# A change to a kernel

A Trainium2 kernel in Tile. Each change is traced through the code before it is run; then its result is given, and at the end why.

## The reference

~~~python
import numpy as np
def setup_inputs():
    m, k, n = 4096, 4096, 4096
    return {
        "a": np.random.randn(m, k).astype(np.float32),
        "b": np.random.randn(k, n).astype(np.float32),
        "alpha": np.float32(0.01),
    }
def reference(a: np.ndarray, b: np.ndarray, alpha: np.float32) -> np.ndarray:
    x = np.matmul(a, b)
    return np.where(x > 0, x, alpha * x)
import numpy as _np_drawn
_drawn = setup_inputs
def setup_inputs():
    _np_drawn.random.seed(242238721)
    return _drawn()
~~~

## The kernel

This version passes the check below.

~~~python
from contextlib import ExitStack
import concourse.bass as bass
import concourse.tile as tile
from concourse import mybir
from concourse._compat import with_exitstack
from concourse.masks import make_identity
P = 128
DT = mybir.dt.float16
BF16 = mybir.dt.bfloat16
FP32 = mybir.dt.float32
U32 = mybir.dt.uint32
SQUARE = mybir.ActivationFunctionType.Square
I32 = mybir.dt.int32
ADD = mybir.AluOpType.add
SUB = mybir.AluOpType.subtract
MULT = mybir.AluOpType.mult
MAX = mybir.AluOpType.max
MIN = mybir.AluOpType.min
LE = mybir.AluOpType.is_le
GE = mybir.AluOpType.is_ge
X = mybir.AxisListType.X
XY = mybir.AxisListType.XY
KC = 8
KW = KC * P
KU = 4
RUNS = [2, 1]
NT = 512
MT = 4
RM = MT * P
TURNS = [[0], [0, 1], [1, 2, 3], [2, 3]]
CACHED = 2
EVEN = 4.0
GREATEST = 1e7
LEAST = 1.0
@with_exitstack
def kernel_body(
    ctx: ExitStack,
    tc: tile.TileContext,
    a: bass.AP,
    b: bass.AP,
    alpha,
    out: bass.AP,
):
    nc = tc.nc
    M, K = a.shape
    K2, N = b.shape
    assert K == K2 == KU * KW
    alpha = float(alpha)
    G = M // (2 * RM)
    J = N // (2 * NT)
    small_pool = ctx.enter_context(tc.tile_pool(name="small", bufs=1))
    a_pool = ctx.enter_context(tc.tile_pool(name="ablk", bufs=2))
    x_pool = ctx.enter_context(tc.tile_pool(name="x", bufs=3))
    b_pool = ctx.enter_context(tc.tile_pool(name="bblk", bufs=2))
    a16_pool = ctx.enter_context(tc.tile_pool(name="a16", bufs=3))
    c_pool = ctx.enter_context(tc.tile_pool(name="c", bufs=2))
    dram_pool = ctx.enter_context(tc.tile_pool(name="kept", bufs=1, space=bass.MemoryType.DRAM))
    psum_pool = ctx.enter_context(tc.tile_pool(name="psum", bufs=1, space=bass.MemoryType.PSUM))
    ident = small_pool.tile([P, P], DT, name="ident")
    make_identity(nc, ident)
    ctx.enter_context(tc.manual_schedule())
    w = small_pool.tile([P, NT], DT, name="w")
    nc.vector.memset(w, 0.0)
    x = small_pool.tile([P, 8], FP32, name="x")
    nc.vector.memset(x, 0.0)
    b_two = [x_pool.tile([P, KC // 2, 2 * NT], FP32, name="b_in", tag="x") for _ in range(2)]
    b_in = [b_two[c // 4][:, c % 4, :] for c in range(KC)]
    a_in = x_pool.tile([P, MT, KW], FP32, name="a_in", tag="x")
    per = KC // RUNS[0]
    src = b[:per * P, :2 * NT].rearrange("(p c) n -> p c n", p=P)
    half = per * P // 2
    nc.sync.dma_start(a_in[:, 0, :half], a[:P, :half])
    nc.scalar.dma_start(a_in[:, 0, half:2 * half], a[:P, half:2 * half])
    nc.scalar.dma_start(b_in[0][:, :NT], src[:, 0, :NT])
    nc.sync.dma_start(b_in[0][:, NT:], src[:, 0, NT:])
    nc.scalar.activation(x, x, SQUARE)
    wp = psum_pool.tile([P, NT], FP32, name="wp", tag="ps3")
    for _ in range(11):
        nc.tensor.matmul(wp, w[:, :P], w, start=True, stop=True)
    at = {}
    bt = {}
    def new_a(g, h, u):
        if (g, h, u) not in at:
            tag = f"a{h + 1}{u // 2 + 1}"
            at[g, h, u] = a_pool.tile([P, KC // 2, RM, 2], DT, name=tag, tag=tag)
        return at[g, h, u]
    def new_b(j, u, nt):
        if (j, u, nt) not in bt:
            tag = f"b{u // 2 + 1}{nt + 1}"
            bt[j, u, nt] = b_pool.tile([P, KC, NT], DT, name=tag, tag=tag)
        return bt[j, u, nt]
    def load_a(row, k0, kw, tiles, to, dt=DT):
        kc = kw // P
        held = []
        def fetch():
            a16 = a16_pool.tile([P, 4 * tiles, kw // 4], dt, name="a16")
            for q in range(4):
                src = a[row:row + tiles * P, k0 + q * kw // 4:k0 + (q + 1) * kw // 4]
                nc.gpsimd.dma_start(a16[32 * q:32 * q + 32], src.rearrange("(g i) w -> i g w", i=32))
            held.append(a16)
        def turn(t0=0, t1=tiles):
            parts = to(t0, t1)
            n = kc // 2 // len(parts)
            src = (held[0][:, 4 * t0:4 * t1, :].rearrange("p g w -> p (g w)").bitcast(U32)
                   .rearrange("p (g j c) -> p g c j", j=32, c=kc // 2))
            for i, part in enumerate(parts):
                nc.vector.transpose(
                    part.rearrange("p c m e -> p c (m e)").bitcast(U32)
                    .rearrange("p c (g i) -> p g c i", i=32),
                    src[:, :, i * n:(i + 1) * n, :],
                )
        return fetch, turn
    def pieces_a(g, h, u, urgent=False):
        if u >= 2 or g:
            return [whole_half(g, h, mt, u // 2) for mt in range(MT) if u % 2 == 0]
        tiles = 2 * RUNS[u]
        kw = KW // RUNS[u]
        def piece(mt, tiles, r):
            def to(t0, t1):
                rows = slice((mt + t0) * P, (mt + t1) * P)
                return [new_a(g, h, u)[:, r * kw // P // 2:(r + 1) * kw // P // 2, rows, :]]
            row = ((g * 2 + h) * MT + mt) * P
            return load_a(row, u * KW + r * kw, kw, tiles, to)
        pieces = [piece(mt, tiles, r) for mt in range(0, MT, tiles) for r in range(RUNS[u])]
        if urgent:
            pieces[:1] = [piece(mt, 2, 0) for mt in range(0, MT, 2)]
        return pieces
    def whole_half(g, h, mt, half):
        def to(t0, t1):
            rows = slice((mt + t0) * P, (mt + t1) * P)
            return [new_a(g, h, 2 * half + k)[:, :, rows, :] for k in range(2)]
        return load_a(((g * 2 + h) * MT + mt) * P, half * 2 * KW, 2 * KW, 1, to)
    def rows_of(mat, u, c, wide, whole):
        if u >= 2 or whole:
            per = 2 * KC
            k0 = u // 2 * 2 * KW
            c += u % 2 * KC
        else:
            per = KC // RUNS[u]
            k0 = u * KW + c // per * per * P
        return mat[k0:k0 + per * P, :].rearrange("(p c) n -> p c n", p=P)[:, c % per:c % per + wide, :]
    def b_rows(j, u, c, wide, nt=None, whole=False):
        n0 = j * 2 * NT + (nt or 0) * NT
        return rows_of(b[:, n0:n0 + (2 * NT if nt is None else NT)], u, c, wide, whole)
    def load_b(j, u, c, wide, nt):
        nc.gpsimd.dma_start(new_b(j, u, nt)[:, c:c + wide, :], b_rows(j, u, c, wide, nt))
    def place(g, h, mt, j, nt):
        row = ((g * 2 + h) * MT + mt) * P
        col = (j * 2 + nt) * NT
        return out[row:row + P, col:col + NT]
    def plain(t):
        return t.rearrange("p c m e -> p (c m e)").rearrange("p (c m) -> p c m", c=KC)
    def a_cols(t, c, mt, is_plain=False):
        rows = slice(mt * P, (mt + 1) * P)
        return plain(t)[:, c, rows] if is_plain else t[:, c // 2, rows, c % 2]
    def new_bank(i):
        return psum_pool.tile([P, NT], FP32, name="ps", tag=f"ps{i}")
    stats = small_pool.tile([P, 3, 2, 16], FP32, name="stats")
    nc.gpsimd.memset(stats[:, 0], 0.0)
    nc.gpsimd.memset(stats[:, 1], 3e38)
    nc.gpsimd.memset(stats[:, 2], 0.0)
    class Measure:
        def __init__(self, which, parts, pairs, room=None):
            self.which, self.parts, self.pairs, self.room = which, parts, pairs, room
            self.held = []
        def place(self, n):
            if self.room is not None:
                return self.room[:, n]
            return a16_pool.tile([P, 2048], BF16, name="sq", tag="a16")
        def square(self, n):
            to = self.place(n)
            nc.scalar.activation(to, self.parts[n], SQUARE)
            self.held.append(to)
        def begin(self):
            for n in range(3):
                self.square(n)
        def end(self):
            total, *more = self.held
            nc.vector.tensor_add(total, total, more[0])
            self.square(3)
            nc.vector.tensor_add(total, total, more[1])
            nc.vector.tensor_add(total, total, self.held[3])
            fold(self.which, total, self.place(2), self.pairs)
    class MeasureApart(Measure):
        def load(self):
            self.loaded = [self.fetch(n) for n in range(3)]
        def fetch(self, n):
            to = self.place(n)
            half, nt, jb = self.parts
            nc.gpsimd.dma_start(
                to.bitcast(DT).rearrange("p (c n) -> p c n", n=NT),
                b_rows(jb, 2 * half + n // 2, n % 2 * 4, 4, nt))
            return to
        def square(self, n):
            to = self.loaded[n] if n < 3 else self.fetch(n)
            nc.scalar.activation(to, to.bitcast(DT), SQUARE)
            self.held.append(to)
    def fold(which, total, turned, pairs, weight=1.0):
        n = 1024
        nc.vector.tensor_add(total[:, :n], total[:, :n], total[:, n:2 * n])
        if not pairs:
            n = 512
            nc.vector.tensor_add(total[:, :n], total[:, :n], total[:, n:2 * n])
        nc.vector.transpose(turned[:, :n].bitcast(U32), total[:, :n].bitcast(U32))
        r = small_pool.tile([P, 16], FP32, name="r")
        if pairs:
            nc.vector.tensor_reduce(r, turned[:, :n].rearrange("p (b k) -> p b k", k=64), axis=X, op=ADD)
        else:
            nc.vector.tensor_reduce(
                r.rearrange("p (b e) -> p b e", e=2),
                turned[:, :n].rearrange("p (b k e) -> p b e k", k=32, e=2), axis=X, op=ADD)
        if weight != 1.0:
            nc.vector.tensor_scalar(r, r, weight, None, op0=MULT)
        for n, op in enumerate((MAX, MIN, ADD)):
            nc.vector.tensor_tensor(stats[:, n, which], stats[:, n, which], r, op)
    class MeasureFirst(Measure):
        def end(self):
            for pairs, n in ((False, 0), (True, 2)):
                if n:
                    self.square(3)
                total = self.held[n]
                nc.vector.tensor_add(total, total, self.held[n + 1])
                fold(self.which, total, self.held[n + 1], pairs, 2.0)
    def halves(t):
        t = t.rearrange("p x y -> p (x y)") if len(t.shape) == 3 else t.rearrange("p c m e -> p (c m e)")
        return [t[:, :2048], t[:, 2048:]]
    def mm(ps, h, u, mt, nt, c, first, last):
        nc.tensor.matmul(
            ps, a_cols(at[0, h, u], c, mt, (h, u) == (0, 0)), bt[0, u, nt][:, c, :],
            start=first, stop=last,
        )
    steps = [
        (t // 2, t % 2, u, i == 0, i == len(turn) - 1)
        for t, turn in enumerate(TURNS)
        for i, u in enumerate(turn)
    ]
    fetches = []
    turns = []
    new = []
    seen = {0}
    for i, (_, h, u, _, _) in enumerate(steps):
        made = pieces_a(0, h, u, i == 1) if i else []
        more = []
        if u not in seen:
            more = [lambda u=u, c=c, nt=nt: load_b(0, u, c, 2, nt)
                    for c in range(0, KC, 2) for nt in range(2)]
        seen.add(u)
        new.append(bool(more))
        fetches.append([fetch for fetch, _ in made] + more)
        turns.append([turn for _, turn in made])
    part = {}
    stores = []
    def leaky(t):
        nc.vector.scalar_tensor_tensor(t, t, alpha, t, op0=MULT, op1=MAX if alpha <= 1 else MIN)
    def spill(t, h, mt, banks):
        for nt in range(2):
            kept = part[h][:, mt, nt * NT:(nt + 1) * NT]
            if t == 0:
                if nt:
                    nc.vector.tensor_copy(kept, banks[mt, nt])
                else:
                    nc.scalar.copy(kept, banks[mt, nt])
            else:
                nc.vector.tensor_add(kept, banks[mt, nt], kept)
        if t:
            kept = part[h][:, mt, :]
            leaky(kept)
            row = (h * MT + mt) * P
            if h == 0:
                nc.sync.dma_start(out[row:row + P, :2 * NT], kept)
            else:
                stores.append((out[row:row + P, :2 * NT], kept))
    runs = RUNS[0]
    rw = per * P
    a_rounded = a_pool.tile([P, MT, KW], DT, name="a_rounded", tag="a22")
    order = [("b", 0), ("a", 0, 0, 1), ("a", 1, 0, 1), ("a", 2, 0, 1), ("a", 3, 0, 1)]
    order += [("b", 1), ("b", 2), ("a", 0, 1, 2), ("b", 3), ("a", 2, 1, 1), ("a", 3, 1, 1)]
    order += [("b", c) for c in range(4, KC)]
    for what, i, *more in order:
        if what == "a":
            r, tiles = more
            k = slice(r * rw, (r + 1) * rw)
            src = a[i * P:(i + tiles) * P, k].rearrange("(t p) k -> p t k", p=P)
            if (i, r) != (0, 0):
                nc.sync.dma_start(a_in[:, i:i + tiles, k], src)
        elif i:
            nc.sync.dma_start(b_in[i], b_rows(0, 0, i, 1)[:, 0, :])
    a0 = new_a(0, 0, 0)
    both = []
    def round_a(i, r, tiles):
        k = slice(r * rw, (r + 1) * rw)
        nc.vector.tensor_copy(a_rounded[:, i:i + tiles, k], a_in[:, i:i + tiles, k])
    def turn_a(i, r, tiles):
        k = slice(r * rw, (r + 1) * rw)
        shared = r and tiles == 1
        if shared and i == MT - 1:
            turned = both.pop()
        else:
            tag = "ps7" if r else f"ps{4 + i}"
            turned = psum_pool.tile([P, per, 2 if r else 1, P], DT, name="turned", tag=tag)
        if shared and i < MT - 1:
            both.append(turned)
        cols = a_rounded[:, :, k].rearrange("m t (p c) -> m t c p", c=per)
        for t in range(tiles):
            slot = i - (MT - 2) if shared else t
            for c in range(per):
                nc.tensor.transpose(turned[:, c, slot, :], cols[:, i + t, c, :], ident)
        if both:
            return
        first = MT - 2 if shared else i
        to = plain(a0)[:, r * per:(r + 1) * per, first * P:(i + tiles) * P]
        turned = turned.rearrange("p c t m -> p c (t m)")
        copy = nc.vector.tensor_copy if r else nc.scalar.copy
        copy(to, turned)
    def round_b(i):
        for nt, copy in ((0, nc.scalar.copy), (1, nc.vector.tensor_copy)):
            copy(new_b(0, 0, nt)[:, i, :], b_in[i][:, nt * NT:(nt + 1) * NT])
    there = {"a": [], "b": []}
    waiting = []
    late = []
    banks = {}
    open_bank = {"late": False}
    def mm0(mt, c, nt, stop=False):
        if (mt, nt) == (MT - 1, 1) and not open_bank["late"]:
            late.append(c)
            return
        started = (mt, nt) in banks
        if not started:
            banks[mt, nt] = new_bank(2 * mt + nt)
        mm(banks[mt, nt], 0, 0, mt, nt, c, not started, stop)
    def work(keep=0):
        now = waiting[:len(waiting) - keep]
        del waiting[:len(now)]
        for nt in range(2):
            for mt, c in now:
                mm0(mt, c, nt)
    def ahead(n):
        return next(m for m in range(len(order) - n) if order[n + 1 + m][0] == "b")
    round_a(*order[1][1:])
    for n, (what, i, *more) in enumerate(order):
        if what == "a":
            r, tiles = more
            if n > 1:
                round_a(i, r, tiles)
            turn_a(i, r, tiles)
            work(2 if r and ahead(n) else 0)
            there["a"] += [(i + t, r) for t in range(tiles)]
            waiting += [(i + t, c) for t in range(tiles) for c in there["b"] if c // per == r]
        else:
            round_b(i)
            work()
            there["b"].append(i)
            waiting += [(mt, i) for mt, r in there["a"] if i // per == r]
            if n < len(order) - 1:
                work(2 if ahead(n) else 1)
        if (what, i) == ("b", 3):
            nc.gpsimd.tensor_copy(x[:, :1], new_b(0, 0, 0)[:, 3, :1])
        if (what, i) == ("a", MT - 1) and more[0]:
            open_bank["late"] = True
            for c in late:
                mm0(MT - 1, c, 1)
    room = x_pool.tile([P, 4, KC // 2 * RM], BF16, name="room", tag="x")
    part[0] = x_pool.tile([P, MT, 2 * NT], FP32, name="part", tag="x")
    for fetch in fetches[1]:
        fetch()
    for nt in range(2):
        for mt, c in waiting:
            mm0(mt, c, nt, stop=c == KC - 1)
    turns[1][0](0, 1)
    for mt in range(MT):
        spill(0, 0, mt, banks)
        if mt == 0:
            turns[1][0](1, 2)
    turns[1][1]()
    turns[1][2]()
    for fetch in fetches[2]:
        fetch()
    for i in range(1, len(steps)):
        t, h, u, first, last = steps[i]
        head = 0 if not new[i] else KC // 2 if last else KC
        groups = [([(mt, c) for c in range(head) for mt in range(MT)], None)]
        if i == 1:
            head = KC // RUNS[u]
            groups = [([(mt, c) for mt in range(MT) for c in range(head)], None)]
        groups += [([(mt, c) for c in range(head, KC)], mt if last else None) for mt in range(MT)]
        following = turns[i + 1] if i + 1 < len(steps) else []
        where = [0, 3] if len(following) < 4 else range(4)
        if i > 1 and i + 1 < len(steps):
            for fetch in fetches[i + 1]:
                fetch()
        if i == 5:
            for u, nt in ((u, nt) for u in range(2) for nt in range(2)):
                for c in range(0, KC, 4):
                    load_b(1, u, c, 4, nt)
        t, h, u, first, last = steps[i]
        if first:
            banks = {(mt, nt): new_bank(2 * mt + nt) for mt in range(MT) for nt in range(2)}
            if h not in part:
                part[h] = x_pool.tile([P, MT, 2 * NT], FP32, name="part", tag="x")
        for g, (todo, leaves) in enumerate(groups):
            for mt, c in todo:
                for nt in range(2):
                    mm(banks[mt, nt], h, u, mt, nt, c, first and c == 0, last and c == KC - 1)
            for piece, turn in enumerate(following):
                if where[piece] == g:
                    turn()
            if leaves is not None:
                spill(t, h, leaves, banks)
        if i == 5:
            first_measure = Measure(0, halves(at[0, 1, 0]) + halves(at[0, 1, 1]), True, room)
            first_measure.begin()
        if i == 6:
            first_measure.end()
    kept = dram_pool.tile([2, KU * KW, NT], DT, name="kept")
    regions = [(0, j) for j in range(1, J)]
    regions += [(g, j) for g in range(1, G) for j in ([2, 0, 3, 1] if g == 2 else [2, 0, 1, 3])]
    def fetch_b(i, quads):
        if i >= len(regions):
            return
        for half, nt in quads:
            for u in (2 * half, 2 * half + 1):
                fetch_unit(i, u, nt)
    def fetch_unit(i, u, nt):
        g, j = regions[i]
        half = u // 2
        t = b_pool.tile([P, KC, NT], DT, name="b", tag=f"b{half + 1}{nt + 1}")
        have_b[i, u, nt] = t
        if g and j == CACHED:
            nc.sync.dma_start(t, rows_of(kept[nt], u, 0, KC, True))
        else:
            for c in range(0, KC, 4):
                nc.gpsimd.dma_start(t[:, c:c + 4, :], b_rows(j, u, c, 4, nt, g > 0))
            if j == CACHED:
                wide = KC // (RUNS + [1, 1])[u]
                for c in range(0, KC, wide):
                    nc.sync.dma_start(rows_of(kept[nt], u, c, wide, False), t[:, c:c + wide, :])
    have_b = {(0, u, nt): bt[1, u, nt] for u in range(2) for nt in range(2)}
    s = {}
    first_a = at[0, 0, 0]
    def flat(t):
        if t is first_a:
            return plain(t).rearrange("p (c e) m -> p c m e", e=2)
        return t.rearrange("p c m e -> p (c m e)")
    def like(t, other):
        return t if other is first_a else t.rearrange("p c m e -> p (c m e)")
    def a_sum(to, x0, x1, op):
        if x0 is first_a or x1 is first_a:
            f = lambda t: flat(t) if t is first_a else t
        else:
            f = flat
        nc.vector.tensor_tensor(f(to), f(x0), f(x1), op)
    def new_s(g, name):
        t = x_pool.tile([P, 2, KC // 2, RM, 2], DT, name=name, tag="x")
        for k in range(2):
            s[g, name, k] = t[:, k]
        return t
    def sum_a(g, name):
        blk = lambda h, half, k: at[g, h, 2 * half + k]
        if name != "s3" and (g, name, 0) not in s:
            new_s(g, name)
        for k in range(2):
            if name == "s1":
                a_sum(s[g, "s1", k], blk(1, 0, k), blk(1, 1, k), ADD)
            elif name == "s2":
                a_sum(s[g, "s2", k], s[g, "s1", k], blk(0, 0, k), SUB)
            elif name == "s3":
                s[g, "s3", k] = blk(1, 0, k)
                a_sum(s[g, "s3", k], blk(0, 0, k), blk(1, 0, k), SUB)
            else:
                a_sum(s[g, "s4", k], blk(0, 1, k), s[g, "s2", k], SUB)
    def operand(g, name, k):
        if name[0] == "s":
            return s[g, name, k]
        return at[g, int(name[1]) - 1, 2 * (int(name[2]) - 1) + k]
    def b_sum(to, x0, x1, op):
        f = lambda t: t.rearrange("p c n -> p (c n)")
        nc.vector.tensor_tensor(f(to), f(x0), f(x1), op)
    def measure(i, which, x, y, jb=None, room=None):
        if jb is not None:
            return MeasureApart(which, (x, y, jb), False)
        if which:
            tiles = [have_b[i, 2 * x + k, y] for k in range(2)]
        else:
            tiles = [at[regions[i][0], x, 2 * y + k] for k in range(2)]
        parts = halves(tiles[0]) + halves(tiles[1])
        if tiles[0] is first_a:
            return MeasureFirst(which, parts, None)
        return Measure(which, parts, not which, room)
    def judge():
        ends = small_pool.tile([P, 3, 2], FP32, name="ends")
        for n, op in enumerate((MAX, MIN, ADD)):
            nc.vector.tensor_reduce(ends[:, n], stats[:, n], axis=X, op=op)
        lines = dram_pool.tile([P, 6], FP32, name="lines")
        nc.sync.dma_start(lines, ends.rearrange("p n w -> p (n w)"))
        line = a16_pool.tile([1, P * 6], FP32, name="line", tag="a16")
        nc.sync.dma_start(line, lines.rearrange("p k -> (p k)").rearrange("(o k) -> o k", o=1))
        by = line.rearrange("o (p n w) -> o n w p", n=3, w=2)
        most, least, total, ok, more = (
            small_pool.tile([1, 2], FP32, name=name) for name in ("most", "least", "total", "ok", "more"))
        for t, n, op in ((most, 0, MAX), (least, 1, MIN), (total, 2, ADD)):
            nc.vector.tensor_reduce(t, by[:, n], axis=X, op=op)
        nc.vector.tensor_scalar(more, least, EVEN, None, op0=MULT)
        nc.vector.tensor_tensor(ok, most, more, LE)
        for t, limit, op in ((most, GREATEST, LE), (least, LEAST, GE), (total, 1e30, LE)):
            nc.vector.tensor_scalar(more, t, limit, None, op0=op)
            nc.vector.tensor_tensor(ok, ok, more, MULT)
        good = small_pool.tile([1, 1], I32, name="good")
        nc.vector.tensor_tensor(good, ok[:, :1], ok[:, 1:], MULT)
        return good
    A11, A12, A22 = (0, 0, 0), (0, 0, 1), (0, 1, 1)
    B11, B12, B21, B22 = ((1, half, nt) for half in range(2) for nt in range(2))
    MEASURED = {
        (0, 1): (None, [A11], B12, B11), (0, 2): (B21, [B22, A22], B12, A12),
        (1, 2): (None, [A11], None, None), (1, 0): (B21, [B22, A12], None, None),
        (1, 1): (B21, [B22, A22], None, None),
        (2, 2): (None, [A11], None, None), (2, 0): (A12, [B11 + (0,)], None, None),
        (2, 3): (B21, [B22, A22], None, None),
        (3, 2): (None, [A11], None, None), (3, 0): (A12, [A22], None, None),
        (3, 1): (B12 + (0,), [B11 + (1,)], None, None), (3, 3): (B12 + (1,), [B11 + (3,)], None, None),
    }
    PRODUCTS = [("a11", 0, 0), ("a12", 1, 0), ("s2", 0, 0), ("s3", 0, 1), ("s1", 0, 0), ("a22", 1, 0), ("s4", 1, 1)]
    HALF = NT // 2
    kept_s = dram_pool.tile([4, P, KC * HALF], DT, name="kept_s")
    side = 0
    def quarter_a(t):
        return t.rearrange("p (c m e) -> p c m e", m=HALF, e=2)
    def rooms(i):
        two = [b_pool.tile([P, 2, KC * HALF], DT, name="q", tag="b12") for _ in range(2)]
        three = [a16_pool.tile([P, KC * HALF], DT, name="sq4", tag="a16") for _ in range(3)]
        tq = {2: two[0][:, 0], 1: two[0][:, 1], 4: two[1][:, 0]}
        sq = {1: three[0], 2: three[1], 3: three[2], 4: two[1][:, 1]}
        return tq, sq
    def quarters_b(i):
        return {(k, n): have_b[i, 2 + k, 1][:, :, n * HALF:(n + 1) * HALF] for k in range(2) for n in range(2)}
    def quarters_s4(g):
        return {(h, k): s[g, "s4", k][:, :, h * HALF:(h + 1) * HALF, :] for h in range(2) for k in range(2)}
    def sums_b(i, tq):
        y = quarters_b(i)
        f = lambda n: tq[n].rearrange("p (c n) -> p c n", n=HALF)
        tt = nc.vector.tensor_tensor
        tt(y[0, 1], y[1, 1], y[0, 1], SUB)
        tt(f(2), y[0, 1], y[0, 0], ADD)
        tt(f(1), y[1, 1], f(2), SUB)
        tt(f(4), y[1, 0], f(2), SUB)
    def sums_s4(g, sq):
        x = {key: q.rearrange("p c m e -> p c (m e)") for key, q in quarters_s4(g).items()}
        f = lambda n: sq[n].rearrange("p (c m) -> p c m", m=2 * HALF)
        tt = nc.vector.tensor_tensor
        tt(f(1), x[1, 0], x[1, 1], ADD)
        tt(f(2), f(1), x[0, 0], SUB)
        tt(f(3), x[0, 0], x[1, 0], SUB)
        tt(f(4), x[0, 1], f(2), SUB)
        for n in range(4):
            nc.sync.dma_start(kept_s[n], sq[n + 1])
    def next_a(g, h, half):
        made = [p for k in range(2) for p in pieces_a(g, h, 2 * half + k)]
        return made
    for i, (g, j) in enumerate(regions):
        final = i == len(regions) - 1
        turning = i + 1 < len(regions) and regions[i + 1][0] != g
        B = lambda half, nt, k: have_b[i, 2 * half + k, nt]
        ybank = 0 if i % 2 == 0 else 4
        zbank = 4 - ybank
        def product(n, banks, first):
            name, half, nt = PRODUCTS[n]
            todo = [(k, c) for k in range(2) for c in range(KC)]
            order = [(mt, k, c) for k, c in todo for mt in range(MT)]
            if final and n == 6:
                order = [(mt, k, c) for mt in range(MT) for k, c in todo]
            for mt, k, c in order:
                t = operand(g, name, k)
                nc.tensor.matmul(
                    banks[mt], a_cols(t, c, mt, t is first_a), B(half, nt, k)[:, c, :],
                    start=first and (k, c) == (0, 0), stop=(k, c) == (1, KC - 1), skip_group_check=not first,
                )
        def new_c(side):
            pairs = [c_pool.tile([P, 2, NT], FP32, name="c", tag=f"c{side}") for _ in range(2)]
            return pairs, [pairs[mt // 2][:, mt % 2, :] for mt in range(MT)]
        def keep(banks, side):
            _, kept = new_c(side)
            for mt in range(MT):
                nc.scalar.copy(kept[mt], banks[mt])
            return kept
        def quarters_product(i, y, acc, other, tq, sq):
            pairs, kept = new_c(side)
            block = lambda r, n: pairs[r][:, :, n * HALF:(n + 1) * HALF]
            b = quarters_b(i)
            x = quarters_s4(g)
            f = lambda n: tq[n].rearrange("p (c n) -> p c n", n=HALF)
            into = lambda bank: [bank[:, m * HALF:(m + 1) * HALF] for m in range(2)]
            onto = lambda r, n: [y[2 * r + m][:, n * HALF:(n + 1) * HALF] for m in range(2)]
            pair = lambda bank: bank.rearrange("p (m n) -> p m n", m=2)
            def part(xq, yq, to, first=False):
                for c in range(KC):
                    for m in range(2):
                        rows = slice(m * P, (m + 1) * P)
                        nc.tensor.matmul(
                            to[m], xq[:, c // 2, rows, c % 2], yq[:, c, :],
                            start=first and (c, m) == (0, 0), stop=c == KC - 1, skip_group_check=True,
                        )
            part(x[0, 1], b[1, 0], onto(0, 0))
            part(x[0, 0], b[0, 0], into(acc), True)
            nc.scalar.copy(block(0, 0), pair(acc))
            part(quarter_a(sq[4]), b[1, 1], onto(0, 1))
            part(quarter_a(sq[2]), f(2), into(acc))
            nc.scalar.copy(block(0, 1), pair(acc))
            part(quarter_a(sq[1]), f(1), into(other), True)
            nc.vector.tensor_add(block(0, 1), pair(other), block(0, 1))
            part(quarter_a(sq[3]), b[0, 1], into(acc))
            for n in (1, 0):
                nc.scalar.copy(block(1, n), pair(acc))
            nc.vector.tensor_add(block(1, 1), pair(other), block(1, 1))
            part(x[1, 1], f(4), onto(1, 0))
            for mt in range(MT):
                nc.vector.tensor_add(kept[mt], y[mt], kept[mt])
            return kept
        def add(acc, banks):
            for mt in range(MT):
                nc.vector.tensor_add(acc[mt], banks[mt], acc[mt])
        def leave(acc, h, nt):
            for mt in range(MT):
                leaky(acc[mt])
                nc.sync.dma_start(place(g, h, mt, j, nt), acc[mt])
        if i == 0:
            for u, nt in ((2, 0), (2, 1), (3, 0), (3, 1)):
                fetch_unit(0, u, nt)
            for to, kept_part in stores:
                nc.gpsimd.dma_start(to, kept_part)
            sum_a(g, "s1")
            sum_a(g, "s2")
        coming = {}
        if turning:
            for h in range(2):
                for half in range(2):
                    coming[h, half] = next_a(g + 1, h, half)
        def fetch_a(h, half, some=slice(None)):
            if turning:
                for fetch, turn in coming[h, half][some]:
                    fetch()
                    turn()
        y = [new_bank(ybank + mt) for mt in range(MT)]
        z = [new_bank(zbank + mt) for mt in range(MT)]
        middle, late_ones, fifth, sixth = MEASURED.get((g, j), (None, [], None, None))
        middle = middle and measure(i, *middle)
        late_ones = [measure(i, *x) for x in late_ones]
        first_of_group = i == 0 or regions[i - 1][0] != g
        in_quarters = g > 0 and not turning and not final
        a_later = turning and g > 0
        middle_apart = isinstance(middle, MeasureApart)
        if middle_apart:
            middle.load()
        product(0, y, True)
        if middle and not middle_apart:
            middle.begin()
        u1 = keep(y, side)
        if middle_apart:
            middle.begin()
        for k in range(2):
            b_sum(B(0, 1, k), B(1, 1, k), B(0, 1, k), SUB)
            b_sum(B(0, 0, k), B(0, 1, k), B(0, 0, k), ADD)
        if middle and not middle_apart:
            middle.end()
        if not a_later:
            fetch_a(0, 0)
        product(1, z, True)
        add(u1, z)
        if first_of_group:
            sum_a(g, "s3")
        leave(u1, 0, 0)
        for k in range(2):
            b_sum(B(1, 0, k), B(1, 0, k), B(0, 0, k), SUB)
        if middle_apart:
            middle.end()
        apart = late_ones and isinstance(late_ones[0], MeasureApart)
        if apart:
            late_ones[0].load()
        fetch_a(0, 0 if a_later else 1)
        product(2, y, False)
        if late_ones:
            late_ones[0].begin()
        u2 = keep(y, 1 - side)
        for k in range(2):
            b_sum(B(0, 0, k), B(1, 1, k), B(0, 0, k), SUB)
        if first_of_group:
            sum_a(g, "s4")
        if late_ones and not apart:
            late_ones[0].end()
        if a_later:
            fetch_a(0, 1)
        z = [new_bank(zbank + mt) for mt in range(MT)]
        product(3, z, True)
        v = keep(z, side)
        if not in_quarters:
            fetch_b(i + 1, [(0, 1)])
        fetch_a(1, 0)
        if apart:
            late_ones[0].end()
        for m in late_ones[1:]:
            m.begin()
            m.end()
        if in_quarters:
            tq, sq = rooms(i)
            if first_of_group:
                sums_s4(g, sq)
                sums_b(i, tq)
        product(4, y, False)
        a21 = None
        if turning:
            new_s(g + 1, "s1")
            t = new_s(g + 1, "s2").rearrange("p k c m e -> p (k c m e)").bitcast(BF16)
            a21 = measure(i + 1, 0, 1, 0, None, t.rearrange("p (n w) -> p n w", n=4))
            a21.begin()
        add(v, y)
        leave(v, 1, 1)
        if in_quarters and not first_of_group:
            for n in (4, 2, 1, 3):
                nc.sync.dma_start(sq[n], kept_s[n - 1])
            sums_b(i, tq)
        if a21:
            a21.end()
        if fifth:
            fifth = measure(i + 1, *fifth)
            fifth.begin()
            fifth.end()
        fetch_b(i + 1, [(0, 0)])
        if final:
            good = judge()
        product(5, z, False)
        fetch_b(i + 1, [(1, 0)])
        add(u2, z)
        fetch_a(1, 1, slice(3))
        leave(u2, 1, 0)
        if sixth:
            sixth = measure(i + sixth[0], *sixth)
            sixth.begin()
            sixth.end()
        fetch_a(1, 1, slice(3, None))
        if turning:
            for name in ("s1", "s2"):
                sum_a(g + 1, name)
        if in_quarters:
            kept_c = quarters_product(i, y, new_bank(zbank + 2), new_bank(zbank + 3), tq, sq)
            for u, nt in ((3, 1), (0, 1), (2, 1), (1, 1)):
                fetch_unit(i + 1, u, nt)
            leave(kept_c, 0, 1)
        else:
            product(6, y, False)
            fetch_b(i + 1, [(1, 1)])
            if final:
                even = nc.values_load(good[0:1, 0:1], min_val=0, max_val=1)
            _, kept_c = new_c(side)
            for mt in range(MT):
                nc.scalar.copy(kept_c[mt], y[mt])
                leaky(kept_c[mt])
                nc.sync.dma_start(place(g, 0, mt, j, 1), kept_c[mt])
        side = 1 - side
    with tc.If(even == 0):
        for m in range(M // RM):
            a_blocks = []
            for u in range(KU):
                t = a_pool.tile([P, KC // 2, RM, 2], BF16, name="a", tag=f"a{u // 2 + 1}{m % 2 + 1}")
                for mt in range(0, MT, 2):
                    to = lambda t0, t1: [t[:, :, (mt + t0) * P:(mt + t1) * P, :]]
                    fetch, turn = load_a((m * MT + mt) * P, u * KW, KW, 2, to, BF16)
                    fetch()
                    turn()
                a_blocks.append(t)
            for n in range(N // NT):
                banks = [new_bank(n % 2 * 4 + mt) for mt in range(MT)]
                cols = slice(n * NT, (n + 1) * NT)
                for u in range(KU):
                    t = b_pool.tile([P, KC, NT], BF16, name="b", tag=f"b{u // 2 + 1}{n % 2 + 1}")
                    src = b[u * KW:(u + 1) * KW, cols].rearrange("(p c) n -> p c n", p=P)
                    nc.gpsimd.dma_start(t, src)
                    for c in range(KC):
                        for mt in range(MT):
                            nc.tensor.matmul(
                                banks[mt], a_cols(a_blocks[u], c, mt), t[:, c, :],
                                start=(u, c) == (0, 0), stop=(u, c) == (KU - 1, KC - 1),
                            )
                for mt in range(MT):
                    t = c_pool.tile([P, 2, NT], FP32, name="c", tag=f"c{mt % 2}")[:, 0]
                    nc.scalar.copy(t, banks[mt])
                    leaky(t)
                    nc.sync.dma_start(out[(m * MT + mt) * P:(m * MT + mt + 1) * P, cols], t)
_INS = ['a', 'b', 'alpha']
_OUTS = [((4096, 4096), 'float32')]
_NUMBERS = {'alpha': 0.009999999776482582}
def kernel(**inputs):
    import numpy as _np
    import concourse.bacc as _bacc
    import concourse.tile as _tile
    from concourse import mybir as _mybir
    from concourse.bass_utils import run_bass_kernel_spmd as _run
    nc = _bacc.Bacc("TRN2", target_bir_lowering=False, num_devices=1)
    arrays, args = {}, []
    for name in _INS:
        if name in _NUMBERS:
            args.append(_NUMBERS[name])
            continue
        a = _np.ascontiguousarray(inputs[name])
        if a.dtype.kind in "iu":
            a = a.astype(_np.int64)
        arrays[f"in_{name}_dram"] = a
        args.append(nc.dram_tensor(f"in_{name}_dram", a.shape, _mybir.dt.from_np(a.dtype), kind="ExternalInput").ap())
    for i, (shape, dtype) in enumerate(_OUTS):
        dt = _mybir.dt.from_np(_np.dtype(dtype))
        args.append(nc.dram_tensor(f"out_{i}_dram", shape, dt, kind="ExternalOutput").ap())
    with _tile.TileContext(nc) as tc:
        kernel_body(tc, *args)
    r = _run(nc, [arrays], core_ids=[0])
    got = tuple(r.results[0][f"out_{i}_dram"] for i in range(len(_OUTS)))
    return got[0]
~~~

## The check

Each version is built for the chip and then run in the instruction-level simulator with its race detector on. The run must end, and the outputs must be finite and agree with the reference within bounds. A version can fail by a data race, a semaphore race, a deadlock, NaN or inf, wrong values, a read of memory that it has not written, or a refusal by the build. The simulator fills memory that was never written with NaN and refuses most reads of bytes that still belong to an earlier tile. Tile gives a tile its slot at its first write; tiles of one tag take their slots in the order in which the code first writes them, while other ready work may be reordered; a deadlock over slots is found when the kernel is built. The race detector takes semaphore waits and drains, with what follows from them, as order. Queue order serves between TensorE's matmuls and transposes, except in the row-tile case below; on another engine it does not order a compute instruction's write after an earlier compute instruction's read, whatever the distance. It also counts as data races, when nothing orders them, two engines on one PSUM bank and 32-partition quadrant, reads included; two matmuls from different row tiles of one tiling mode into one bank and quadrant; and two Pool instructions in which different Q7 cores both read or both write the same 16 partitions, the cores being counted from each operand's start partition. A wait on an engine's compute instruction covers its earlier compute instructions. Most reads of SBUF or PSUM bytes last written under another tensor's name are refused, padding included.

## Change 1, to the kernel above

~~~diff
--- before.py
+++ after.py
@@ -513,13 +513,15 @@
         (0, 1): (None, [A11], B12, B11), (0, 2): (B21, [B22, A22], B12, A12),
         (1, 2): (None, [A11], None, None), (1, 0): (B21, [B22, A12], None, None),
         (1, 1): (B21, [B22, A22], None, None),
-        (2, 2): (None, [A11], None, None), (2, 0): (A12, [B11 + (0,)], None, None),
+        (2, 2): (None, [A11], None, None), (2, 0): (A12, [], None, None),
         (2, 3): (B21, [B22, A22], None, None),
         (3, 2): (None, [A11], None, None), (3, 0): (A12, [A22], None, None),
-        (3, 1): (B12 + (0,), [B11 + (1,)], None, None), (3, 3): (B12 + (1,), [B11 + (3,)], None, None),
+        (3, 1): (B12 + (0,), [], None, None), (3, 3): (B12 + (1,), [], None, None),
     }
+    EARLY = [(2, 0), (2, 3), (3, 1)]
     PRODUCTS = [("a11", 0, 0), ("a12", 1, 0), ("s2", 0, 0), ("s3", 0, 1), ("s1", 0, 0), ("a22", 1, 0), ("s4", 1, 1)]
     HALF = NT // 2
+    b_late = False
     kept_s = dram_pool.tile([4, P, KC * HALF], DT, name="kept_s")
     side = 0
     def quarter_a(t):
@@ -563,7 +565,8 @@
         zbank = 4 - ybank
         def product(n, banks, first):
             name, half, nt = PRODUCTS[n]
-            todo = [(k, c) for k in range(2) for c in range(KC)]
+            order_k = ks if name in ("s2", "s1") else (0, 1)
+            todo = [(k, c) for k in order_k for c in range(KC)]
             order = [(mt, k, c) for k, c in todo for mt in range(MT)]
             if final and n == 6:
                 order = [(mt, k, c) for mt in range(MT) for k, c in todo]
@@ -571,7 +574,7 @@
                 t = operand(g, name, k)
                 nc.tensor.matmul(
                     banks[mt], a_cols(t, c, mt, t is first_a), B(half, nt, k)[:, c, :],
-                    start=first and (k, c) == (0, 0), stop=(k, c) == (1, KC - 1), skip_group_check=not first,
+                    start=first and (k, c) == todo[0], stop=(k, c) == todo[-1], skip_group_check=not first,
                 )
         def new_c(side):
             pairs = [c_pool.tile([P, 2, NT], FP32, name="c", tag=f"c{side}") for _ in range(2)]
@@ -647,21 +650,28 @@
         in_quarters = g > 0 and not turning and not final
         a_later = turning and g > 0
         middle_apart = isinstance(middle, MeasureApart)
-        if middle_apart:
-            middle.load()
+        early = measure(i, *B11) if (g, j) in EARLY else None
+        if early:
+            early.begin()
+        ks = (1, 0) if b_late else (0, 1)
+        b_late = in_quarters
         product(0, y, True)
+        if early:
+            early.end()
         if middle and not middle_apart:
             middle.begin()
         u1 = keep(y, side)
         if middle_apart:
-            middle.begin()
-        for k in range(2):
+            middle.load()
+        for k in ks:
             b_sum(B(0, 1, k), B(1, 1, k), B(0, 1, k), SUB)
             b_sum(B(0, 0, k), B(0, 1, k), B(0, 0, k), ADD)
         if middle and not middle_apart:
             middle.end()
         if not a_later:
             fetch_a(0, 0)
+        if middle_apart:
+            middle.begin()
         product(1, z, True)
         add(u1, z)
         if first_of_group:
@@ -679,7 +689,7 @@
         if late_ones:
             late_ones[0].begin()
         u2 = keep(y, 1 - side)
-        for k in range(2):
+        for k in ks:
             b_sum(B(0, 0, k), B(1, 1, k), B(0, 0, k), SUB)
         if first_of_group:
             sum_a(g, "s4")
@@ -740,7 +750,7 @@
                 sum_a(g + 1, name)
         if in_quarters:
             kept_c = quarters_product(i, y, new_bank(zbank + 2), new_bank(zbank + 3), tq, sq)
-            for u, nt in ((3, 1), (0, 1), (2, 1), (1, 1)):
+            for u, nt in ((3, 1), (1, 1), (2, 1), (0, 1)):
                 fetch_unit(i + 1, u, nt)
             leave(kept_c, 0, 1)
         else:
@@ -749,12 +759,17 @@
             if final:
                 even = nc.values_load(good[0:1, 0:1], min_val=0, max_val=1)
             _, kept_c = new_c(side)
+            def store(mt):
+                nc.sync.dma_start(place(g, 0, mt, j, 1), kept_c[mt])
             for mt in range(MT):
                 nc.scalar.copy(kept_c[mt], y[mt])
                 leaky(kept_c[mt])
-                nc.sync.dma_start(place(g, 0, mt, j, 1), kept_c[mt])
+                if not (final and mt == MT - 1):
+                    store(mt)
         side = 1 - side
-    with tc.If(even == 0):
+    with tc.If(even == 1) as inputs:
+        store(MT - 1)
+    with inputs.Else():
         for m in range(M // RM):
             a_blocks = []
             for u in range(KU):
@@ -779,7 +794,7 @@
                                 start=(u, c) == (0, 0), stop=(u, c) == (KU - 1, KC - 1),
                             )
                 for mt in range(MT):
-                    t = c_pool.tile([P, 2, NT], FP32, name="c", tag=f"c{mt % 2}")[:, 0]
+                    t = c_pool.tile([P, 2, NT], FP32, name="c", tag=f"c{side}")[:, 0]
                     nc.scalar.copy(t, banks[mt])
                     leaky(t)
                     nc.sync.dma_start(out[(m * MT + mt) * P:(m * MT + mt + 1) * P, cols], t)
~~~

### Trace

1. The diff in order.
 - `MEASURED`: the late lists of (2,0), (3,1) and (3,3) become empty, and `EARLY` names (2,0), (2,3), (3,1).
 - `b_late = False`: a new Python flag.
 - `product`: the k order follows `ks` for "s2" and "s1"; `start`/`stop` follow `todo`.
 - Region head: `early` (B11 of the region, tag a16, `stats`), `ks`, and `middle.load()` moved after `keep`; apart `begin` moved after the first b_sums.
 - b_sum loops over `ks`.
 - Fetch order after `quarters_product`: (3,1),(1,1),(2,1),(0,1), tags b22 and b12.
 - Final store: the row block of `mt == 3` moves into `tc.If(even == 1)`; the fallback becomes `Else`.
 - Fallback tiles use tag `c{side}`.

2. Are names bound? `b_late` is assigned at function level and in the loop, both in `kernel_body`, so `ks = (1, 0) if b_late else (0, 1)` reads it before `b_late = in_quarters`. `product` closes over `ks` and is first called after its assignment. `store` is defined in the else branch, which the final region takes because `in_quarters` requires `not final`. After the loop `g, j` remain (3,3), and `kept_c` remains the final tiles. All bound.

3. `product`: can `start` be wrong? "s2" and "s1" are products 2 and 4, both called with `first=False`, so no start flag is set and both accumulate onto y, which product 0 opened with `todo[0] == (0,0)`. With ks (1,0), `todo[-1]` is (0,7), the last matmul per bank. Products 1, 3, 5 and 6 keep (0,1). The Trainium skill says only the first matmul of a group clears the written-bits, which still holds. The sum over k is unchanged as a set.

4. `early`: `measure(i, *B11)` is `measure(i, 1, 0, 0)`; tiles `have_b[i,0,0]` and `have_b[i,1,0]`, each [128, 8, 512] flattened to 4096 and halved into 2048 columns. `pairs` is False, as for other B measures. Are the tiles raw at that point? The first writer of B(0,0,k) in the region is the b_sum after `keep(y, side)`. `early.end()` issues `square(3)`, the last read, before that. Tile orders the vector write after the scalar read. Raw B11 is what is measured.

5. Is the coverage right? The old apart measures took B11 for j=0, 1 and 3; the new ones run in (2,0), (3,1), (2,3), so j = 0, 1, 3. Rows are grouped differently (whole=True): each sum still covers 16 c values times 32 partitions, 512 squares per column. For normal data the spread of such sums is well under the factor `EVEN` = 4. `judge()` runs in the final region, after all of these.

6. a16 has three slots. Could `early` deadlock? Take (2,0): the previous region (2,2) is in quarters and holds sq[1], sq[2], sq[3]. Their last readers are matmuls in `quarters_product`, the last being `part(quarter_a(sq[3]), ...)`, plus the `kept_s` DMAs, all issued earlier. The scalar squares wait for those; those matmuls wait on scalar copies into c, placed earlier on the scalar queue. B(0,0) came from `fetch_b(i + 1, [(0, 0)])`, before product 5. No edge runs back.

7. `early.end`: after the first add, `more[0]` has had its last read and frees a slot for `square(3)`; after the second add `more[1]` frees a slot for `place(2)`. Five first writes over three slots, in code order. Nothing else takes a16 between begin and end. Then (2,0) and (2,3) go on to `middle.begin()` with three more, whose slots come from early's vector chain, which does not depend on them. Closed.

8. The moved `middle.load`: only (3,1) and (3,3) are apart, and neither turns, so `fetch_a` between load and begin issues nothing. In (3,1) the gpsimd DMAs wait for early's slots; that vector chain needs only scalar squares. Earlier gpsimd work is the region's own units from the preceding `fetch_unit`. `begin` squares loaded tiles in place on scalar, before product 1. `end` fetches the fourth after `more[0]` frees. The source is input `b`, so later sums in SBUF do not matter. `rooms` takes a16 after that. In (3,3) there are no early slots; sq tiles from (3,1) are released in its `quarters_product`.

9. Empty late lists: `apart = late_ones and ...` is `[]`, falsy; `late_ones[1:]` is empty. `if late_ones` guards the index.

10. New fetch order. Tag b12 holds rooms `two[0]` (tq 2, 1) and `two[1]` (tq 4, sq 4). Last reads: `two[0]` at `part(sq[1], f(1))`, `two[1]` at `part(x[1,1], f(4))`. Tag b22: unit 3 is last read at `part(sq[4], b[1,1])`, unit 2 at `part(sq[3], b[0,1])`. The releases come as unit 3, `two[0]`, unit 2, `two[1]`, which is exactly the new order. The gpsimd queue therefore waits in the order in which PE frees. The next j is never `CACHED`, as j=2 only opens a group, which follows a turning region. `have_b` is keyed, so slot identity does not matter.

11. b_sum with ks (1,0): for each k, B(0,1,k) then B(0,0,k); no crossing between k values. The later loop writes B(0,0,k) from B(1,1,k) alone, after product 2 read B(0,0,k). Same values.

12. Final store. Rows of mt 0, 1, 2 are stored before the branch; mt 3 is stored under `even == 1`. `even` is bounded 0 to 1 and is 1 for this data, so the block of `out` is written exactly once. If it were 0, Else writes all of `out`. Does `kept_c[3]` hold its value? It is written by scalar copy and `leaky` before the branch; the DMA waits through Tile. `inputs.Else()` directly follows its If.

13. Slots in Else: `side` was flipped, so `c{side}` is the tag of u2, whose last read is `leave(u2, 1, 0)`, before the branch. `kept_c` sits in the other tag, so no fallback tile waits on a release made only in the If arm. Four tiles per n rotate over two slots, each freed by its DMA. Shape [P, 2, NT] matches the tag. Other fallback pools have no user in the If arm.

14. Forecast: no fault found. The riskiest new access is the If-arm read of `kept_c[3]`, closed by `leaky(kept_c[mt])` before it and the flipped tag in Else; next is early's scalar read of B(0,0), closed by its place ahead of the b_sum. A small doubt remains on how Tile balances a release made within one arm, which is not shown.

Verdict before the run: it passes the check (chance of passing: 84 in 100).

### Result

The version passed the check. It also gave the right result on a Trainium2 chip.

## Why change 1 passed

A near version deadlocked:

~~~text
DeadlockException: Deadlock detected!
Tile b_6783 (needed by I-6784, InstDMACopy from kernel.py::432) is waiting for a slot of tag 'b11' of pool 'bblk' (bufs=2); all of that tag's slots are held by b_6115, b_6118.
Tile sq_6431 (needed by I-6432, InstActivation from kernel.py::172) is waiting for a slot of tag 'a16' of pool 'a16' (bufs=3); all of that tag's slots are held by sq_6357, sq_6427, sq_6429.
If the tiles on a line above must be live at the same time, raise bufs= for their tag or give some of them another tag.
  line 824, in kernel: with _tile.TileContext(nc) as tc:
~~~

From that version to this one:

~~~diff
--- before.py
+++ after.py
@@ -657,9 +657,9 @@
         b_late = in_quarters
         product(0, y, True)
+        if early:
+            early.end()
         if middle and not middle_apart:
             middle.begin()
         u1 = keep(y, side)
-        if early:
-            early.end()
         if middle_apart:
             middle.load()
~~~

The riskiest place is the `a16` pool, `bufs=3`. In regions (2,0) and (2,3) `early.begin()` and `middle.begin()` each first-write three `sq` tiles there. `if early: early.end()` now stands before `middle.begin()`, so early's `self.square(3)` precedes middle's squares on the scalar queue. The first `tensor_add` frees `more[0]` for `square(3)`, the second frees `more[1]` for `place(2)`, and `fold` then releases `total`; middle gets its slots in turn.

The near version put `early.end()` after `middle.begin()` and `keep`. Early's two first adds free two slots, which middle's first two squares take. Middle's third square needs the slot of early's `total`. That is released only after `tensor_add(total, total, self.held[3])`, whose `square(3)` now stands behind middle's third square in the scalar order. This fits the message: `sq_6431` waits, likely middle's third; `sq_6357` is likely early's `total`, and `sq_6427`, `sq_6429` middle's first two. The `b11` line is likely downstream: a later fetch waits for tiles that the stuck region still has to read.

The deciding rule, that tiles of one tag are first written in code order, is the check's; the code's `manual_schedule()` and the message agree.

The trace in hindsight. Step 7 decided it: "Five first writes over three slots" recounts as three in `begin`, one in `square(3)`, one in `place(2)`, and it states that nothing else takes a16 between begin and end, which is the property the near version broke.

Step 10 is false in "j=2 only opens a group": `regions` starts (0,1), (0,2), (0,3), so j=2 comes second there. The conclusion stands, because the new fetch order runs only where `in_quarters` needs `g > 0`.

Step 11 is false in "from B(1,1,k) alone": `b_sum(B(0, 0, k), B(1, 1, k), B(0, 0, k), SUB)` also reads B(0,0,k). Its conclusion stands, because each call reads and writes tiles of one k only.

The pass, on the chip too, settles step 14's doubt about a release made within one arm for this build. The Else arm on hardware: not run, as far as the result shows.

To carry over. When a change nests two users of one small tag, check whether the first user's remaining first writes come before the second's in code order; if not, the second can take the freed slots while the last one waits on the first.
